# A change to a kernel

A Trainium2 kernel in Tile for eight cores. Each change is traced through the code before it is run; then its result is given, and at the end why.

## The inputs

From the reference program:

~~~python
D_MODEL = 1024
BATCH = 1
SEQ = 256
DEPTH = 1
DEC_BATCH = 1
DEC_SEQ = 2048
PAST_LEN = 128
GRID_W = 64
WIN_ROWS = 8
WIN_COLS = 16
NA_HEADS = 8
NA_HEAD_DIM = D_MODEL // 16
NA_WIDTH = NA_HEADS * NA_HEAD_DIM
F_GROUPS = 8
F_GROUP_DIM = D_MODEL // 16
F_WIDTH = F_GROUPS * F_GROUP_DIM
MIX_WIDTH = NA_WIDTH + F_WIDTH
IN_WIDTH = 4 * NA_WIDTH + 2 * F_WIDTH
Q_BLOCK_COLS = 16
N_COL_BLOCKS = GRID_W // Q_BLOCK_COLS
K_SLAB_COLS = 2 * Q_BLOCK_COLS
RMS_EPS = 1e-6
NEG_INF = -1e30
kernel_name = 'hybrid_na_fourier_encoder'
_drawn_inputs = setup_float32
def setup_float32(seed: int = 0) -> dict:
    key = jax.random.key(0)
    ks = jax.random.split(key, 12)
    f32 = jnp.float32
    nrm = lambda k, shp: jax.random.normal(k, shp, f32)
    return {
        'x_prompt': nrm(ks[0], (BATCH, SEQ, D_MODEL)),
        'x_sample': nrm(ks[1], (DEC_BATCH, DEC_SEQ, D_MODEL)),
        'w_in': nrm(ks[2], (DEPTH, D_MODEL, IN_WIDTH)) * D_MODEL ** -0.5,
        'rpb': nrm(ks[3], (DEPTH, NA_HEADS, 2 * WIN_ROWS - 1, 2 * WIN_COLS - 1)) * 0.5,
        'w_fourier': nrm(ks[4], (DEPTH, F_WIDTH, F_WIDTH)) * F_WIDTH ** -0.5,
        'b_fourier': nrm(ks[5], (DEPTH, F_WIDTH)) * 0.01,
        'g_pre': 1.0 + 0.1 * nrm(ks[6], (DEPTH, D_MODEL)),
        'g_na': 1.0 + 0.1 * nrm(ks[7], (DEPTH, NA_WIDTH)),
        'g_f': 1.0 + 0.1 * nrm(ks[8], (DEPTH, F_WIDTH)),
        'w_out': nrm(ks[9], (DEPTH, MIX_WIDTH, D_MODEL)) * MIX_WIDTH ** -0.5,
        'g_post': 1.0 + 0.1 * nrm(ks[10], (DEPTH, D_MODEL)),
    }
def setup_float32(seed=0):
    import zlib
    import numpy as np
    out = dict(_drawn_inputs(seed))
    spreads = {}
    factors = {'b_fourier': 7.811}
    for name, (base, spread) in spreads.items():
        noise = np.random.default_rng([zlib.crc32(name.encode()), seed]).standard_normal(out[name].shape)
        drawn = base * np.exp(spread * noise) if base else spread * noise
        out[name] = __import__('jax').numpy.asarray(drawn.astype(out[name].dtype))
    for name, factor in factors.items():
        out[name] = (out[name] * factor).astype(out[name].dtype)
    return out
def setup_inputs():
    return {k: jnp.asarray(v).astype(jnp.bfloat16) for k, v in setup_float32(0).items()}
~~~

## The kernel

This version passes the check below.

~~~python
import contextlib
import numpy as np
import ml_dtypes
from concourse import mybir
import concourse.bass as bass
from concourse.libnrt import get_dma_mask_from_physical, logical_to_physical_core_id
BF = mybir.dt.bfloat16
F32 = mybir.dt.float32
ALU = mybir.AluOpType
ACTF = mybir.ActivationFunctionType
EPS = 1e-6
BIG = 1e30
NWARM = 14
SW, SWP = 64, 128
NPA, NPP = 23 * SW, 7 * SWP
def input_shard_spec():
    c = ("core_a", "core_b", "hbm")
    return {
        "x_prompt": (None, c, None),
        "x_sample": (None, c, None),
        "rpb": (None, c, None, None),
    }
def phys_of(arm, r):
    lg = arm.logical - arm.logical % 8 + r
    return logical_to_physical_core_id(lg, 0, trn_type="TRN2")
def bf(a):
    return np.ascontiguousarray(a).astype(ml_dtypes.bfloat16)
def make_consts():
    c = np.arange(64)
    ang = 2 * np.pi * np.outer(c, c) / 64
    C, S = np.cos(ang), np.sin(ang)
    perm = np.array([4 * (n % 16) + n // 16 for n in range(64)])
    ch = np.zeros((128, 64))
    chan = np.zeros((16, 4), int)
    for i in range(16):
        for sl in range(2):
            t = 4 * i + 2 * sl
            if sl == 0 and i == 15:
                ch[:64, t], ch[:64, t + 1] = C[perm, 32], C[perm, 0]
                chan[i, 0], chan[i, 1] = 32, 0
            else:
                s_ = 2 * i + 2 if sl == 0 else 2 * i + 1
                ch[:64, t], ch[:64, t + 1] = C[perm, s_], S[perm, s_]
                chan[i, 2 * sl], chan[i, 2 * sl + 1] = s_, 64 - s_
    cp = np.array([chan[n % 16, n // 16] for n in range(64)])
    sc = 1.0 / np.sqrt(256 * 64)
    chp = np.zeros((128, 256))
    chp[:64] = np.concatenate([C[:, cp], S[:, cp], -S[:, cp], -C[:, cp]], 1)[perm] * sc
    k1 = np.arange(128)[None, :]
    s_ = np.arange(128)
    n1p = np.arange(128)[:, None]
    n1s = (s_ // 16 * 16 + s_ % 4 * 4 + s_ // 4 % 4)[:, None]
    G = np.zeros((128, 18, 2, 128))
    for n2 in range(18):
        if n2 < 16:
            a = 2 * np.pi * ((k1 * (16 * n1s + n2)) % 2048) / 2048
        else:
            a = 2 * np.pi * ((k1 * (2 * n1p + n2 - 16)) % 256) / 256
        G[:, n2, 0] = np.cos(a)
        G[:, n2, 1] = np.sin(a)
    W2 = np.zeros((2, 16, 2, 2, 2, 8, 2, 2, 2))
    for n2 in range(16):
        for k2 in range(16):
            a = 2 * np.pi * ((n2 * k2) % 16) / 16
            co, si = np.cos(a), np.sin(a)
            for last in range(2):
                for sl in range(2):
                    w = W2[last, n2, :, sl, :, k2 // 2, sl, :, k2 % 2]
                    if last and sl == 0:
                        w[0, 0, 0] = w[0, 1, 1] = co
                        w[1, 0, 0] = w[1, 1, 1] = -si
                    else:
                        w[0, 0, :] = co
                        w[1, 0, :] = -si
                        w[0, 1, 0], w[0, 1, 1] = -si, si
                        w[1, 1, 0], w[1, 1, 1] = -co, co
    W2 = W2.reshape(2, 128, 64) / np.sqrt(2048 * 64)
    ka = np.zeros((64, 8, 288))
    for R in range(8):
        for f in range(256):
            ka[(4 * R + f % 4) % 16, R, f] = 1
            ka[16 + f // 4 % 32, R, f] = 1
        for f in range(32):
            ka[R % 2 * 32 + f, R, 256 + f] = 1
    qa = np.zeros((64, 18, 128))
    inside = lambda start, n, m: [(start + d) % m for d in range(n)]
    for p in range(128):
        for j in range(4):
            for i in range(4):
                gr, qc = 8 * i + p // 64 * 4 + p % 4, 16 * j + p // 4 % 16
                qa[:48, 4 * j + i, p] = BIG
                qa[inside(min(max(gr - 4, 0), 24), 8, 16), 4 * j + i, p] = 0
                qa[[16 + m for m in inside(min(max(qc - 8, 0), 48), 16, 32)], 4 * j + i, p] = 0
        for a in range(2):
            ws = min(max(p % 64 - 8, 0), 48)
            qa[:, 16 + a, p] = BIG
            qa[ws:ws + 16, 16 + a, p] = 0
    small = np.concatenate([ch, chp, W2[0], W2[1], np.ones((128, 4))], 1)
    r = np.arange(128)
    mm = np.concatenate([r[:, None] % w == r[None, :] % w for w in (32, 64)], 1).astype(np.float32)
    return bf(np.eye(128)), bf(small), bf(G.reshape(128, 18 * 2 * 128)), mm, bf(ka.reshape(64, -1)), bf(qa.reshape(64, -1))
def kernel(tc, ins, outs):
    nc = tc.nc
    G8 = [list(range(8))]
    id_np, small_np, G_np, mm_np, ka_np, qa_np = make_consts()
    id_d = nc.inline_tensor(id_np, name="c_id")
    small_d = nc.inline_tensor(small_np, name="c_small")
    G_d = nc.inline_tensor(G_np, name="c_G")
    mm_d = nc.inline_tensor(mm_np, name="c_mm")
    ka_d = nc.inline_tensor(ka_np, name="c_ka")
    qa_d = nc.inline_tensor(qa_np, name="c_qa")
    NS = small_np.shape[1]
    xs, xp = ins["x_sample"][0], ins["x_prompt"][0]
    w_in = ins["w_in"][0]
    wov = ins["w_out"][0]
    padd = nc.dram_tensor("padd", [16 * (NPA + 1)], BF)
    paddP = nc.dram_tensor("paddP", [64 * (NPP + 1)], BF)
    ET = mybir.EngineType
    BQ, BK, BV, BZA, BU, BZF = 0, 512, 1024, 1536, 2048, 2560
    V, S, P, T = nc.vector, nc.scalar, nc.gpsimd, nc.tensor
    with contextlib.ExitStack() as st:
        pool = st.enter_context(tc.sbuf_pool(name="sb", bufs=1))
        wpool = st.enter_context(tc.sbuf_pool(name="wp", bufs=1))
        rot = st.enter_context(tc.sbuf_pool(name="rot", bufs=2))
        rot3 = st.enter_context(tc.sbuf_pool(name="rot3", bufs=3))
        pj_pool = st.enter_context(tc.psum_pool(name="pj", bufs=3))
        qk_pool = st.enter_context(tc.psum_pool(name="qk", bufs=2))
        py_pool = st.enter_context(tc.psum_pool(name="py", bufs=3))
        pj = lambda: pj_pool.tile([128, 512], F32, name="pj")
        py = lambda: py_pool.tile([128, 512], F32, name="py")
        nbank = [0]
        def bank():
            nbank[0] += 1
            return (pj, qk)[nbank[0] // 2 % 2]()
        qk = lambda: qk_pool.tile([128, 512], F32, name="qk")
        st.enter_context(tc.manual_schedule(engines={ET.PE, ET.Activation, ET.DVE, ET.Pool, ET.SP}))
        def sbt(shape, dt, name):
            return pool.tile(shape, dt, name=name)
        idt = sbt([128, 128], BF, "idt")
        ident = idt[:]
        small = sbt([128, NS], BF, "small")
        xn = sbt([128, 2, 1024], BF, "xn")
        xpn = sbt([32, 1024], BF, "xpn")
        rp = sbt([64, 465], BF, "rp")
        vt = sbt([16, 128], BF, "vt")
        gna = sbt([128, 4], BF, "gna")
        wuk, wqv = (wpool.tile([128, 16, 512], BF, name=n) for n in ("wuk", "wqv"))
        W = {BU: wuk[:, 0:8], BK: wuk[:, 8:16], BQ: wqv[:, 0:8], BV: wqv[:, 8:16]}
        W.update({b_: wpool.tile([128, 8, 512], BF, name=f"w{b_}")[:] for b_ in (BZA, BZF)})
        Gs = wpool.tile([128, 18, 2, 128], BF, name="Gs")
        wf = sbt([128, 4, 512], BF, "wf")
        wo = sbt([128, 8, 1024], BF, "wo")
        gpost = sbt([128, 512], BF, "gpost")
        xr = sbt([128, 4, 512], BF, "xr")
        gpostP = sbt([128, 256], BF, "gpostP")
        xrP = sbt([128, 256], BF, "xrP")
        mm_ = sbt([128, 256], F32, "mm_")
        chC, chP, W2, W2l = small[:, 0:64], small[:, 64:320], small[:, 320:384], small[:, 384:448]
        ones = small[:, 448:449]
        hT = sbt([128, 8, 288], BF, "hT")
        src = {t: sbt([128, 4, 288], BF, "s_" + t) for t in "kqv"}
        su, sup = sbt([128, 4, 256], BF, "su"), sbt([128, 4, 32], BF, "sup")
        kd, qd, vd = (sbt([128, 8, 288], BF, "d_" + t) for t in "kqv")
        q2 = sbt([128, 18, 128], BF, "q2")
        vp = sbt([128, 256], BF, "vp")
        us = wpool.tile([128, 8, 256], BF, name="us")
        up = sbt([128, 8, 32], BF, "up")
        zs = sbt([128, 8, 288], BF, "zs")
        vecs = sbt([128, 16], F32, "vecs")
        halfg = sbt([128, 8], F32, "halfg")
        nhalf = sbt([128, 1], F32, "nhalf")
        yT = sbt([64, 4, 8, 64], BF, "yT")
        yTP = sbt([64, 8, 32], BF, "yTP")
        yf_src = sbt([64, 16, 128], BF, "yf_src")
        yfP_src = sbt([64, 256], BF, "yfP_src")
        fx = sbt([128, 4, 256], BF, "fx")
        fxP = sbt([128, 4, 32], BF, "fxP")
        ya = sbt([128, 4, 4, 64], BF, "ya")
        yaP = sbt([128, 4, 32], BF, "yaP")
        pad = sbt([64, NPA + NPP], BF, "pad")
        raw = sbt([128, 16, SW], BF, "raw")
        raw2 = sbt([128, 4, 48, 4], BF, "raw2")
        rawP = sbt([128, 6, SWP], BF, "rawP")
        vS = sbt([128, 34, 64], BF, "vS")
        ssx = sbt([128, 4], F32, "ssx")
        inv = sbt([128, 4], F32, "inv")
        xsc = wpool.tile([128, 3, 1024], BF, name="xsc")
        warm = sbt([128, 512], BF, "warm")
        nc.sync.dma_start(out=xpn[:], in_=xp)
        for h in range(2):
            nc.sync.dma_start(out=xn[:, h], in_=xs.rearrange("(r h c) d -> h c r d", r=4, h=2)[h])
        nc.sync.dma_start(out=idt[:], in_=id_d[:])
        hold = [None]
        def load(out, in_):
            d = nc.sync.dma_start(out=out, in_=in_)
            if hold[0] is not None:
                tc.add_manual_dep(d.ins, hold[0].ins.name, mybir.DependencyInfo(mybir.DependencyClass.Sync, mybir.DependencyReason.DATA), reason="let the exchange go first")
                hold[0] = None
            return d
        def load_w(base, k0=0, k1=8):
            load(W[base][:, k0:k1], w_in.rearrange("(k p) n -> p k n", p=128)[:, k0:k1, base:base + 512])
        load_w(BU, 0, 4)
        nc.sync.dma_start(out=vt[0:8], in_=ins["g_pre"][0].rearrange("(k p) -> k p", p=128))
        nc.sync.dma_start(out=vt[8:12], in_=ins["b_fourier"][0].rearrange("(k p) -> k p", p=128))
        nc.sync.dma_start(out=vt[12:16], in_=ins["g_f"][0].rearrange("(k p) -> k p", p=128))
        load_w(BU, 4, 8)
        load_w(BK)
        nc.sync.dma_start(out=rp[:], in_=ins["rpb"][0].rearrange("a b c -> a (b c)").to_broadcast([64, 465]))
        load_w(BQ)
        nc.sync.dma_start(out=gna[:], in_=ins["g_na"][0].rearrange("(q j) -> q j", j=4))
        V.memset(warm[:], 0.0)
        actw = sbt([128, 1], F32, "actw")
        S.activation(out=actw[:], in_=warm[:, 0:1], func=ACTF.Exp)
        V.memset(nhalf[:], -0.5)
        P.memset(pad[:], 0.0)
        wps = py()
        for i in range(NWARM):
            T.matmul(wps[:], lhsT=warm[:, 0:128], rhs=warm[:], start=True, stop=True)
        def rsqrt(out, ss, n, Pn=128):
            t = rot3.tile([128, 1], F32, name="rs_t")
            V.tensor_scalar(out=t[:Pn], in0=ss, scalar1=1.0 / n, scalar2=EPS, op0=ALU.mult, op1=ALU.add)
            P.tensor_tensor(out=out, in0=t[:Pn], in1=nhalf[:Pn], op=ALU.pow)
        xt = [(xn[:, 0], 128), (xn[:, 1], 128), (xpn[:], 32)]
        ssh = sbt([128, 4], F32, "ssh")
        def rms(i):
            xa, Pn = xt[i]
            S.activation(out=xsc[:Pn, i, 0:512], in_=xa[:, 0:512], func=ACTF.Square, scale=1.0 / 32, accum_out=ssx[:Pn, i:i + 1])
            V.tensor_tensor_reduce(out=xsc[:Pn, i, 512:1024], in0=xa[:, 512:1024], in1=xa[:, 512:1024], scale=1.0 / 1024, scalar=EPS, op0=ALU.mult, op1=ALU.add, accum_out=ssh[:Pn, i:i + 1])
            P.tensor_tensor(out=ssx[:Pn, i:i + 1], in0=ssx[:Pn, i:i + 1], in1=ssh[:Pn, i:i + 1], op=ALU.add)
            P.tensor_tensor(out=inv[:Pn, i:i + 1], in0=ssx[:Pn, i:i + 1], in1=nhalf[:Pn], op=ALU.pow)
        for i in (2, 0, 1):
            rms(i)
        pv = qk()[:].bitcast(BF)
        phs = [pj()[:].bitcast(BF) for _ in range(3)]
        def xscale(i):
            xa, Pn = xt[i]
            V.tensor_scalar(out=xsc[:Pn, i], in0=xa, scalar1=inv[:Pn, i:i + 1], scalar2=None, op0=ALU.mult)
            for k in range(8):
                ph = phs[k // 3]
                o = (k % 3) * 288 + 128 * i
                T.transpose(ph[:, o:o + Pn], xsc[:Pn, i, k * 128:(k + 1) * 128], ident[:Pn, :Pn])
        xscale(0)
        xscale(2)
        T.transpose(pv[:, 0:16], vt[:], ident[0:16, 0:16])
        xscale(1)
        V.tensor_copy(out=vecs[:], in_=pv[:, 0:16])
        for k in range(8):
            pin = phs[k // 3][:, (k % 3) * 288:(k % 3 + 1) * 288]
            if k % 5 in (1, 3):
                S.activation(out=hT[:, k], in_=pin, func=ACTF.Copy, scale=vecs[:, k:k + 1])
            else:
                V.tensor_scalar(out=hT[:, k], in0=pin, scalar1=vecs[:, k:k + 1], scalar2=None, op0=ALU.mult)
        rpv = rp[:].rearrange("p (a b) -> p a b", b=31)
        V.tensor_scalar(out=pad[:, 0:NPA].rearrange("p (a b) -> p a b", b=SW)[:, 4:19, 16:47], in0=rpv, scalar1=-1.0, scalar2=None, op0=ALU.mult)
        V.tensor_scalar(out=pad[:, NPA:].rearrange("p (a b) -> p a b", b=SWP)[:, :, 48:79], in0=rpv[:, 4:11], scalar1=-1.0, scalar2=None, op0=ALU.mult)
        def loads_bias():
            load(padd[:].rearrange("(q n) -> q n", q=16)[:, 0:NPA], pad[0:16, 0:NPA])
            load(paddP[:].rearrange("(q n) -> q n", q=64)[:, 0:NPP], pad[:, NPA:])
            load(small[:], small_d[:])
            load_w(BV)
        def loads_raw():
            rawf = raw[:].rearrange("p a b -> p (a b)")[:, 0:15 * SW + 48]
            for R2 in range(2):
                load(rawf[64 * R2:64 * R2 + 64], bass.AP(padd, (7 - 4 * R2) * SW + 15, [[NPA, 16], [-SW, 4], [1, 15 * SW + 48]]))
            rawPf = rawP[:].rearrange("p a b -> p (a b)")[:, 0:5 * SWP + 64]
            for rr in range(2):
                load(rawPf[64 * rr:64 * rr + 64], bass.AP(paddP, (1 - rr) * SWP + 63, [[NPP, 64], [1, 5 * SWP + 64]]))
        def loads_G():
            load(Gs[:].rearrange("p a b c -> p (a b c)"), G_d[:])
        def loads_aug():
            load(kd[64:128].rearrange("p a b -> p (a b)"), ka_d[:])
            load(q2[64:128].rearrange("p a b -> p (a b)"), qa_d[:])
        def loads_zw():
            load_w(BZF)
            load_w(BZA)
            wfv = ins["w_fourier"][0].rearrange("(R c) n -> R c n", R=8)
            load(wf[:, 0], wfv[:, 2:33:2])
            load(wf[:, 1], wfv[:, 62:30:-2])
            load(wf[:, 2], wfv[:, 1:32:2])
            load(wf[:, 3], wfv[:, 63:32:-2])
            load(wf[15:128:16, 1], wfv[:, 0])
        def loads_out():
            load(wo[:, 4:8], wov[512:1024].rearrange("(k p) n -> p k n", p=128))
            load(wo[:, 0:4], wov[0:512].rearrange("(q j) n -> q j n", j=4))
            load(mm_[:], mm_d[:])
            for n in range(2):
                load(gpost[64 * n:64 * n + 64], ins["g_post"][:, 512 * n:512 * n + 512].to_broadcast([64, 512]))
                for r in range(4):
                    load(xr[64 * n + 16 * r:64 * n + 16 * r + 16], xs.rearrange("(r j c) d -> r c j d", r=4, j=4)[r, :, :, 512 * n:512 * n + 512])
            for g in range(4):
                load(gpostP[32 * g:32 * g + 32], ins["g_post"][:, 256 * g:256 * g + 256].to_broadcast([32, 256]))
                load(xrP[32 * g:32 * g + 32], xp[:, 256 * g:256 * g + 256])
        ev_n = [0]
        def evac(out, in_, scale=None):
            ev_n[0] += 1
            if ev_n[0] % 2:
                if scale is None:
                    V.tensor_copy(out=out, in_=in_)
                else:
                    V.tensor_scalar(out=out, in0=in_, scalar1=scale, scalar2=None, op0=ALU.mult)
            else:
                S.activation(out=out, in_=in_, func=ACTF.Copy, scale=1.0 if scale is None else scale)
        def reuse(name, shape=(128, 8, 512)):
            t = wpool.tile(list(shape), BF, name=name)
            return t[:].rearrange("p a b -> p (a b)")
        shared = [kd[:], qd[:], vd[:], us[:], up[:], fx[:], fxP[:]]
        with tc.collective(replica_groups=G8, shared_outs=shared, sems=7) as cc:
            def send(n, out, in_, pat, **kw):
                inc = cc.remote_dma_broadcast_einops(out, in_, remote_sem=cc.sems[n], rearrange=pat, **kw)
                hold[0] = cc.last_trigger
                cc.wait_inc(cc.sems[n], inc, acquire=[out])
            PAT = "R (S p) j f -> S (j p) R f"
            def proj(t, base, k_outer=False):
                if k_outer:
                    ps = [qk(), qk(), py(), py()]
                    for k in range(8):
                        for j in range(4):
                            T.matmul(ps[j][:, 0:288], lhsT=W[base][:, k, j:512:4], rhs=hT[:, k], start=(k == 0), stop=(k == 7))
                    for j in range(4):
                        evac(su[:, j].rearrange("p (a r b) -> p a b r", a=4, r=4), ps[j][:, 0:256].rearrange("p (a b r) -> p a b r", a=4, r=4))
                    for j in range(4):
                        evac(sup[:, j], ps[j][:, 256:288])
                else:
                    for j in range(4):
                        p = bank()
                        for k in range(8):
                            T.matmul(p[:, 0:288], lhsT=W[base][:, k, j:512:4], rhs=hT[:, k], start=(k == 0), stop=(k == 7))
                        evac(src[t][:, j], p[:, 0:288], -0.125 if t == "q" else None)
            loads_bias()
            loads_raw()
            loads_G()
            loads_aug()
            proj("u", BU, True)
            send(0, us[0:64], su[:], PAT, sizes={"S": 8})
            send(1, up[0:64], sup[:], PAT, sizes={"S": 8})
            P.memset(vd[64:128], 0.0)
            proj("k", BK)
            send(2, kd[0:64], src["k"][:], PAT, sizes={"S": 8})
            proj("q", BQ)
            send(3, qd[0:64], src["q"][:], PAT, sizes={"S": 8})
            P.tensor_copy(out=raw2[:].rearrange("p a t r -> p a r t"), in_=raw[:].rearrange("p (a r) t -> p a r t", r=4)[:, :, :, 0:48])
            proj("v", BV)
            hold[0] = None
            send(4, vd[0:64], src["v"][:], PAT, sizes={"S": 8})
            loads_zw()
            loads_out()
            P.tensor_copy(out=q2[0:64, 16:18].rearrange("p a (s f) -> p (a s) f", f=32), in_=qd[0:64, :, 256:288])
            for j in range(4):
                P.tensor_copy(out=q2[0:64, 4 * j:4 * j + 4].rearrange("p i (s f) -> p (i s) f", f=64), in_=qd[0:64, :, 64 * j:64 * j + 64])
            abyy = reuse("wuk", (128, 16, 512))
            AB = abyy[:, 0:1024].rearrange("p (a b) -> p a b", b=64)
            ABP = sbt([128, 2, 256], BF, "ABP")
            yy = abyy[:, 4096:8192]
            Yt = yy[:, 0:2048].rearrange("p (i n r c) -> p i n r c", i=16, n=16, r=2)
            YT = yy[:, 2048:4096].rearrange("p (a b) -> p a b", b=128)
            usf = us[:].rearrange("p a b -> p (a b)")
            upf = up[:].rearrange("p a b -> p (a b)")
            for g in range(2):
                p = bank()
                for e in range(8):
                    n2 = 8 * g + e
                    T.matmul(p[:, 64 * e:64 * e + 64], lhsT=usf[0:64, n2:2048:16], rhs=chC[0:64], start=True, stop=True)
                evac(AB[:, 8 * g:8 * g + 8], p[:].rearrange("p (a b) -> p a b", a=8))
            p = bank()
            for e in range(2):
                T.matmul(p[:, 256 * e:256 * e + 256], lhsT=upf[0:64, e:256:2], rhs=chP[0:64], start=True, stop=True)
            evac(ABP[:], p[:].rearrange("p (a b) -> p a b", a=2))
            for g in range(4):
                p = bank()
                for e in range(4):
                    n2 = 4 * g + e
                    o = p[:, 128 * e:128 * e + 128]
                    T.matmul(o[:, 0:64], lhsT=Gs[:, n2, 0], rhs=AB[:, n2], start=True, stop=True)
                    T.matmul(o[:, 64:128], lhsT=Gs[:, n2, 1], rhs=AB[:, n2], start=True, stop=True)
                pin = p[:].rearrange("p (n i c) -> p n i c", n=8, i=16)
                o = Yt[:, :, 4 * g:4 * g + 4].rearrange("p i n r c -> p (n r) i c")
                evac(o, pin)
            p = bank()
            o = p[0:64, 0:256]
            A0, B0, mB0 = ABP[:, 0, 0:64], ABP[:, 0, 64:128], ABP[:, 0, 128:192]
            A1, B1, mB1, mA1 = (ABP[:, 1, 64 * i:64 * i + 64] for i in range(4))
            for e, (la, lb) in enumerate(((A1, mB1), (mA1, B1))):
                for i, (l, g_) in enumerate(((A0, Gs[:, 16, 0]), (mB0, Gs[:, 16, 1]), (la, Gs[:, 17, 0]), (lb, Gs[:, 17, 1]))):
                    T.matmul(o[:, 128 * e:128 * e + 128], lhsT=l, rhs=g_, start=(i == 0), stop=(i == 3))
            evac(yfP_src[:], o)
            for g in range(2):
                p = bank()[:].bitcast(BF)
                for i in range(8):
                    T.transpose(p[:, 128 * i:128 * i + 128], Yt[:, 8 * g + i].rearrange("p a b c -> p (a b c)"), ident)
                evac(YT[:, 8 * g:8 * g + 8], p[:].rearrange("p (a b) -> p a b", b=128))
            for g in range(4):
                p = bank()
                ne = 4 if g < 3 else 3
                T.matmul(p[0:64, 0:128 * ne], lhsT=W2, rhs=YT[:, 4 * g:4 * g + ne], start=True, stop=True)
                if g == 3:
                    T.matmul(p[0:64, 384:512], lhsT=W2l, rhs=YT[:, 15], start=True, stop=True)
                evac(yf_src[:, 4 * g:4 * g + 4], p[0:64].rearrange("p (a b) -> p a b", b=128))
            send(5, fx[:].rearrange("p a b -> p (a b)").rearrange("p (a b) -> p a b", b=128), yf_src[:], "R (S j) i f -> S (R i) j f", sizes={"S": 8})
            send(6, fxP[:], yfP_src[:].rearrange("p (S f) -> p S f", S=8), "R (j p) S f -> S (R p) j f", sizes={"j": 4})
        CS = (0, 8, 24, 32)
        def vprompt():
            p = pj()[:].bitcast(BF)
            for a in range(2):
                T.matmul(p[:, 64 * a:64 * a + 64], lhsT=vp[:, 128 * a:128 * a + 128], rhs=ident[:, 0:64], is_transpose=True)
            V.tensor_copy(out=vS[:, 32:34, 0:64], in_=p[:, 0:128].rearrange("p (a b) -> p a b", b=64))
        vsp = {}
        def vs_pe(j):
            p = vsp[j] = pj()[:].bitcast(BF)
            for R in range(8):
                T.matmul(p[:, 64 * R:64 * R + 64], lhsT=vd[:, R, 4 * CS[j]:4 * CS[j] + 128], rhs=ident[:, 0:64], is_transpose=True)
        def vs_ev(j):
            S.activation(out=vS[:, 8 * j:8 * j + 8, 0:64], in_=vsp[j][:, 0:512].rearrange("p (a b) -> p a b", b=64), func=ACTF.Copy)
        rcs = [reuse(n, (128, 16, 512)).rearrange("p (r n) -> p r n", r=8) for n in ("wuk", "wqv")]
        rcP = reuse("us", (128, 8, 256)).rearrange("p (r n) -> p r n", r=8)
        def slot(c, r):
            if c == 4:
                return rcP[:, r]
            return rcs[c // 2][64 * (c % 2):64 * (c % 2) + 64, r]
        mine = [sbt([128, 512], BF, f"fin{c}") for c in range(4)] + [sbt([128, 256], BF, "finP")]
        ofs = reuse("xsc", (128, 3, 1024))
        of = [ofs[:, 512 * c:512 * c + 512] for c in range(4)] + [sbt([128, 256], F32, "ofP")[:]]
        inf = sbt([128, 5], F32, "inf")
        mf = sbt([128, 4, 288], BF, "mf")
        sqf = sbt([128, 4, 288], BF, "sqf")
        o1 = outs[1][0].rearrange("(R r j c) d -> j r c R d", R=8, r=4, j=4)
        o1own = outs[1][0].rearrange("(R r j c) d -> R j r c d", R=8, r=4, j=4)[0]
        o0 = outs[0][0].rearrange("(R t) (g n) -> g t R n", R=8, g=4)
        with tc.collective(replica_groups=G8, shared_outs=[ya[:], yaP[:], rcP] + rcs, sems=11) as cc:
            def send(n, out, in_, pat, **kw):
                inc = cc.remote_dma_broadcast_einops(out, in_, remote_sem=cc.sems[n], rearrange=pat, **kw)
                cc.wait_inc(cc.sems[n], inc, acquire=[out])
            def gather(c):
                per = 16 if c == 4 else 32
                for arm in tc.SwitchCoreId([ET.Pool], n=128):
                    r = arm.logical % 8
                    me, t = phys_of(arm, r), phys_of(arm, 0)
                    m = get_dma_mask_from_physical(me, t)
                    kw = dict(remote_sem=cc.sems[5 + c], local_sem=cc.sems[10], pid=t % 8, routing_id=arm.pa.rid, dma_engine_mask=m)
                    if c == 4:
                        cc.remote_dma(slot(c, r), mine[c][:], **kw)
                    elif r != 0:
                        for n in range(2):
                            cc.remote_dma(slot(c, r)[:, 512 * n:512 * n + 512], mine[c][64 * n:64 * n + 64], **kw)
                    if c == 3:
                        cc.wait_inc(cc.sems[10], (9 if r else 1) * bin(m).count("1"), acquire_for_writing=[t_[:] for t_ in mine], block_collective=True)
                    if r == 0:
                        cc.wait_inc(cc.sems[5 + c], (4 if c == 4 else 3) * per + 4 * per // 2, acquire=[slot(c, q) for q in range(0 if c == 4 else 1, 8)])
                for arm in tc.SwitchCoreId([ET.SP], n=128):
                    if arm.logical % 8 == 0:
                        if c < 4:
                            for n in range(2):
                                nc.sync.dma_start(out=o1own[c, :, :, 512 * n:512 * n + 512], in_=mine[c][64 * n:64 * n + 64])
                        for r in range(4):
                            if c == 4:
                                nc.sync.dma_start(out=o0[r], in_=rcP[32 * r:32 * r + 32])
                            else:
                                h = 64 * (c % 2) + 16 * r
                                nc.sync.dma_start(out=o1[c, r, :, 1:8], in_=rcs[c // 2][h:h + 16, 1:8])
            tiles = [("p", 0), ("p", 1)] + [("s", j, i) for j in range(4) for i in range(4)]
            NB = 3
            Pt = [sbt([128, 512], BF, f"P{i}") for i in range(NB)]
            state = {}
            def s_qk(i):
                t = tiles[i]
                ps = qk()
                if t[0] == "s":
                    _, j, ii = t
                    a, b = max(2 * ii - 1, 0), min(2 * ii + 3, 8)
                    ch0, t0 = (1 if ii == 0 else 0), (16, 8, 8, 0)[j]
                    n = 128 * (b - a)
                    bias = raw2[:, ch0:ch0 + b - a, t0:t0 + 32].rearrange("p a t r -> p a (t r)")
                    T.matmul(ps[:, 0:n], lhsT=q2[:, 4 * j + ii], rhs=kd[:, a:b, 4 * CS[j]:4 * CS[j] + 128], start=True, stop=True)
                    vsl = [8 * j + R for R in range(a, b)]
                    w = 128
                else:
                    n, w = 256, 64
                    bias = rawP[:, 2 - 2 * t[1]:6 - 2 * t[1], 0:64]
                    T.matmul(ps[:, 0:n], lhsT=q2[:, 16 + t[1]], rhs=kd[:, :, 256:288], start=True, stop=True)
                    vsl = [32, 33]
                state[i] = dict(n=n, vsl=vsl, ps=ps, bias=bias, w=w)
            def s_min(i):
                d = state[i]
                n, w, ps, bias = d["n"], d["w"], d["ps"], d["bias"]
                Lt = rot.tile([128, 512], F32, name="Lt")
                mn = rot3.tile([128, 1], F32, name="mn")
                g3 = lambda x: x[:, 0:n].rearrange("p (a b) -> p a b", b=w)
                V.tensor_tensor_reduce(out=g3(Lt), in0=g3(ps), in1=bias, scale=1.0, scalar=3e38, op0=ALU.add, op1=ALU.min, accum_out=mn[:])
                d.update(Lt=Lt, mn=mn)
            def s_exp(i):
                d = state[i]
                n = d["n"]
                rs = rot.tile([128, 1], F32, name="rs")
                S.activation(out=Pt[i % NB][:, 0:n], in_=d["Lt"][:, 0:n], func=ACTF.Exp, bias=d["mn"][:], scale=-1.0, accum_out=rs[:])
                d["rs"] = rs
            def s_norm(i, between):
                d = state[i]
                rr = rot.tile([128, 1], F32, name="rr")
                V.reciprocal(out=rr[:], in_=d["rs"][:])
                between()
                dg = d["dg"] = rot3.tile([128, 128], BF, name="dg")
                V.tensor_scalar(out=dg[:], in0=ident, scalar1=rr[:], scalar2=None, op0=ALU.mult)
            def s_pt(i):
                d = state[i]
                d["py"] = py()
                p = d["py"]
                for m in range(len(d["vsl"])):
                    T.matmul(p[:, 128 * m:128 * m + 128], lhsT=Pt[i % NB][:, 128 * m:128 * m + 128], rhs=d["dg"][:], start=True, stop=True)
                PT = d["PT"] = rot3.tile([128, 512], BF, name="PT")
                S.activation(out=PT[:, 0:d["n"]], in_=p[:, 0:d["n"]], func=ACTF.Copy)
            def s_pv(i):
                for x in (0, 1):
                    state[i - 1 + x]["y"] = state[i]["py"][64 * x:64 * x + 64, 0:128]
                for m in range(4):
                    for x in (0, 1):
                        d = state[i - 1 + x]
                        if m < len(d["vsl"]):
                            T.matmul(d["y"], lhsT=vS[:, d["vsl"][m]], rhs=d["PT"][:, 128 * m:128 * m + 128], start=(m == 0), stop=(m == len(d["vsl"]) - 1), tile_position=(0, 64 * x))
            def s_y(i):
                t, y = tiles[i], state[i]["y"]
                if t[0] == "s":
                    o = yT[:, t[1], 2 * t[2]:2 * t[2] + 2].rearrange("p a b -> p (a b)")
                else:
                    o = yTP[:, 4 * t[1]:4 * t[1] + 4].rearrange("p a b -> p (a b)")
                V.tensor_copy(out=o, in_=y)
                PA = "R (j p) S f -> S (R p) j f"
                if i == 1:
                    send(4, yaP[:], yTP[:], PA, sizes={"j": 4})
                elif t[0] == "s" and t[2] == 3:
                    send(t[1], ya[:, t[1]], yT[:, t[1]], PA, sizes={"j": 4})
            fd = {}
            def z_pe(m):
                p = fd["z", m] = pj()
                for k in range(8):
                    lw = W[BZA][:, k, m:512:4] if m < 4 else W[BZF][:, k, 128 * (m - 4):128 * (m - 4) + 128]
                    T.matmul(p[:, 0:288], lhsT=lw, rhs=hT[:, k], start=(k == 0), stop=(k == 7))
            def z_ev(m):
                p = fd["z", m]
                th = rot.tile([128, 288], BF, name="th")
                sg = rot.tile([128, 288], BF, name="sg")
                S.activation(out=th[:], in_=p[:, 0:288], func=ACTF.Tanh, scale=0.5)
                V.scalar_tensor_tensor(out=sg[:], in0=th[:], scalar=1.0, in1=p[:, 0:288], op0=ALU.add, op1=ALU.mult)
                g = halfg[:, 4 + m:5 + m] if m < 4 else halfg[:, m - 4:m - 3]
                if m < 4:
                    P.tensor_scalar(out=zs[:, m], in0=sg[:], scalar1=g, scalar2=None, op0=ALU.mult)
                else:
                    P.tensor_scalar(out=zs[:, m, 0:256].rearrange("p (a r c) -> p a r c", a=4, r=4), in0=sg[:, 0:256].rearrange("p (a c r) -> p a r c", a=4, r=4), scalar1=g, scalar2=None, op0=ALU.mult)
                    P.tensor_scalar(out=zs[:, m, 256:288], in0=sg[:, 256:288], scalar1=g, scalar2=None, op0=ALU.mult)
            def yf_pe(m):
                p = fd["f", m] = pj()
                for j in range(4):
                    T.matmul(p[:, 0:256], lhsT=wf[:, j, 128 * m:128 * m + 128], rhs=fx[:, j].rearrange("p (r a c) -> p a r c", r=4, a=4), start=(j == 0), stop=(j == 3))
                for j in range(4):
                    T.matmul(p[:, 256:288], lhsT=wf[:, j, 128 * m:128 * m + 128], rhs=fxP[:, j], start=(j == 0), stop=(j == 3))
            def yf_ev(m):
                p = fd["f", m]
                bfv = vecs[:, 8 + m:9 + m]
                V.scalar_tensor_tensor(out=mf[:, m], in0=p[:, 0:288], scalar=bfv, in1=zs[:, 4 + m], op0=ALU.add, op1=ALU.mult)
            def yf_late(m):
                S.activation(out=sqf[:, m], in_=fd["f", m][:, 0:288], func=ACTF.Square, bias=vecs[:, 8 + m:9 + m])
            def grp(c):
                return (4, 32, 256) if c == 4 else (2, 64, 512)
            def tok(t, j, c):
                return t[:, j, 256:288] if c == 4 else t[:, j, 64 * c:64 * c + 64]
            def mm_tok(p, lh, rhs, c, js=range(4)):
                G, nt, _ = grp(c)
                for j in js:
                    for g in range(G):
                        T.matmul(p[nt * g:nt * g + nt], lhsT=lh(j), rhs=rhs(j, g), start=(j == 0), stop=(j == 3), tile_position=(0, nt * g))
            def rs_n(out, in_, n):
                w = in_.shape[-1]
                t = rot3.tile([128, w], F32, name=f"rs{w}")
                V.tensor_scalar(out=t[:], in0=in_, scalar1=1.0 / n, scalar2=EPS, op0=ALU.mult, op1=ALU.add)
                P.tensor_tensor(out=out, in0=t[:], in1=nhalf[:].to_broadcast([128, w]), op=ALU.pow)
            def os_pe():
                p = fd["os"] = pj()
                for c in range(5):
                    mm_tok(p[:, c:c + 1], lambda j: tok(sqf, j, c), lambda j, g: ones, c)
            def os_ev():
                rs_n(inf[:], fd["os"][:, 0:5], 512)
            def of_pe(c, js=range(4)):
                w = grp(c)[2]
                if 0 in js:
                    fd["of", c] = pj()
                p = fd["of", c]
                mm_tok(p[:, 0:w], lambda j: tok(mf, j, c), lambda j, g: wo[:, 4 + j, w * g:w * g + w], c, js)
            def of_ev(c):
                w = grp(c)[2]
                S.activation(out=of[c], in_=fd["of", c][:, 0:w], func=ACTF.Copy, scale=inf[:, c:c + 1])
            fs = {}
            def fb(c):
                nt = grp(c)[1]
                sqa = rot3.tile([128, 4, 64], BF, name="sqa")
                ma = rot3.tile([128, 4, 64], BF, name="ma")
                fs[c] = dict(sq=sqa[:, :, 0:nt], ma=ma[:, :, 0:nt], ya=yaP[:] if c == 4 else ya[:, c])
                fq(c)
            def rc(t, c):
                return t if c == 4 else t.rearrange("p j (r c) -> p j c r", r=4)
            def cr(t, c):
                return t if c == 4 else t.rearrange("p j (c r) -> p j c r", r=4)
            def fa(c):
                d = fs[c]
                zv = zs[:, 0:4, 256:288] if c == 4 else zs[:, 0:4, 64 * c:64 * c + 64]
                V.tensor_tensor(out=rc(d["ma"], c), in0=cr(d["ya"], c), in1=cr(zv, c), op=ALU.mult)
            def fq(c):
                if c in (2, 3):
                    S.activation(out=rc(fs[c]["sq"], c), in_=cr(fs[c]["ya"], c), func=ACTF.Square)
                else:
                    P.tensor_tensor(out=rc(fs[c]["sq"], c), in0=cr(fs[c]["ya"], c), in1=cr(fs[c]["ya"], c), op=ALU.mult)
            def fs_pe(c):
                p = fs[c]["ps"] = (qk if c in (2, 3) else pj)()
                mm_tok(p[:, 0:1], lambda j: fs[c]["sq"][:, j], lambda j, g: ones, c)
                fs[c]["ina"] = rot.tile([128, 1], F32, name="ina")
            def fs_ev(c):
                rs_n(fs[c]["ina"][:], fs[c]["ps"][:, 0:1], 512)
            def fm_pe(c):
                w = grp(c)[2]
                p = fs[c]["pm"] = pj()
                mm_tok(p[:, 0:w], lambda j: fs[c]["ma"][:, j], lambda j, g: wo[:, j, w * g:w * g + w], c)
            def fm_o(c):
                d = fs[c]
                w = grp(c)[2]
                o = d["o"] = rot.tile([128, 512], F32, name="o")[:, 0:w]
                d["junk"] = rot.tile([128, 512], BF, name="junk")[:, 0:w]
                d["ss"] = rot.tile([128, 1], F32, name="ss")
                V.scalar_tensor_tensor(out=o, in0=d["pm"][:, 0:w], scalar=d["ina"][:], in1=of[c], op0=ALU.mult, op1=ALU.add)
            def fm_op(c, eng):
                d = fs[c]
                d["op"] = rot.tile([128, 512], F32, name="op")[:, 0:grp(c)[2]]
                eng.tensor_tensor(out=d["op"], in0=d["o"], in1=gpostP[:] if c == 4 else gpost[:], op=ALU.mult)
            def fm_ev(c):
                fm_o(c)
                fm_op(c, P)
            def fm_late(c):
                d = fs[c]
                h = 288 if c == 3 else grp(c)[2]
                S.activation(out=d["junk"][:, 0:h], in_=d["o"][:, 0:h], func=ACTF.Square, accum_out=d["ss"][:])
                if c == 3:
                    d["ss2"] = rot.tile([128, 1], F32, name="ss2")
                    V.tensor_tensor_reduce(out=d["junk"][:, h:512], in0=d["o"][:, h:512], in1=d["o"][:, h:512], scale=1.0, scalar=0.0, op0=ALU.mult, op1=ALU.add, accum_out=d["ss2"][:])
            def fr_bank(c):
                fs[c]["pr"] = (qk if c in (2, 3, 4) else pj)()
            def fr_pe(c):
                if "pr" not in fs[c]:
                    fr_bank(c)
                p = fs[c]["pr"]
                parts = ["ss", "ss2"] if c == 3 else ["ss"]
                for n in parts:
                    T.matmul(p[:, 0:1], lhsT=mm_[:, 0:128] if c == 4 else mm_[:, 128:256], rhs=fs[c][n][:], start=(n == "ss"), stop=(n == parts[-1]))
            def fr_ev(c):
                fs[c]["ino"] = rot.tile([128, 1], F32, name="ino")
                rs_n(fs[c]["ino"][:], fs[c]["pr"][:, 0:1], 1024)
            def fo(c):
                d = fs[c]
                V.scalar_tensor_tensor(out=mine[c][:], in0=d["op"], scalar=d["ino"][:], in1=xrP[:] if c == 4 else xr[:, c], op0=ALU.mult, op1=ALU.add)
                gather(c)
            V.tensor_scalar(out=halfg[:, 0:4], in0=vecs[:, 12:16], scalar1=0.5, scalar2=None, op0=ALU.mult)
            V.tensor_scalar(out=halfg[:, 4:8], in0=gna[:], scalar1=0.5, scalar2=None, op0=ALU.mult)
            nop = lambda *a: None
            FL = {"ra": (fr_bank, nop, nop), "z": (z_pe, z_ev, nop), "yf": (yf_pe, yf_ev, yf_late), "os": (os_pe, os_ev, nop), "of": (of_pe, nop, of_ev), "fq": (nop, fb, nop), "fa": (nop, fa, nop), "fs": (fs_pe, fs_ev, nop), "fm": (fm_pe, fm_ev, fm_late), "fr": (fr_pe, fr_ev, nop), "fo": (nop, fo, nop), "vs": (vs_pe, nop, vs_ev)}
            plan = """z4|z5|z6|z7|yf0|yf1 vs1|yf2|yf3 vs2|fq4 z0|z1 os|fq0 z2 vs3 fs4|z3 fs0|fa0 fa4 of0|fm0 fq1|fa1 ra0 of1 fr0|fs1 fo0 fm1|of4 fr1"""
            sched = {}
            for i, fl in enumerate(plan.split("|")):
                sched[i] = [(f.rstrip("01234567"), *(int(c) for c in f[-1:] if c.isdigit())) for f in fl.split()]
            NT = len(tiles)
            s_qk(0)
            for i in range(len(sched)):
                if i == 2:
                    V.tensor_copy(out=vp[:].rearrange("p (s f) -> p s f", f=32), in_=vd[:, :, 256:288])
                def ys():
                    if 0 <= i - 4 < NT and i % 2:
                        s_y(i - 5)
                        s_y(i - 4)
                if 0 <= i - 2 < NT:
                    s_norm(i - 2, ys)
                else:
                    ys()
                if i < NT:
                    s_min(i)
                post = sched.get(i - 1, [])
                for f in sorted(post, key=lambda f: f[0] == "fm"):
                    FL[f[0]][1](*f[1:])
                if 0 <= i - 1 < NT:
                    s_exp(i - 1)
                if 0 <= i - 3 < NT and i % 2 == 0:
                    s_pv(i - 3)
                for f in post:
                    if f[0] == "of":
                        of_ev(*f[1:])
                if 0 <= i - 2 < NT:
                    s_pt(i - 2)
                for f in post:
                    if f[0] != "of":
                        FL[f[0]][2](*f[1:])
                if i == 2:
                    vprompt()
                    vs_pe(0)
                    vs_ev(0)
                if i + 1 < NT:
                    s_qk(i + 1)
                for f in sched.get(i, []):
                    FL[f[0]][0](*f[1:])
            def warm_pe(n):
                p = py()
                for _ in range(n):
                    T.matmul(p[:], lhsT=warm[:, 0:128], rhs=warm[:], start=True, stop=True)
            s_norm(15, lambda: (s_y(12), s_y(13)))
            s_min(17)
            fr_ev(1)
            s_exp(16)
            s_exp(17)
            s_pt(15)
            of_ev(4)
            fm_pe(4)
            s_norm(16, nop)
            s_pt(16)
            of_pe(2, (0,))
            s_norm(17, nop)
            fb(2)
            s_pt(17)
            of_pe(2, (1,))
            fo(1)
            fm_o(4)
            fa(2)
            s_pv(15)
            of_pe(2, (2,))
            fs_pe(2)
            of_pe(2, (3,))
            fm_late(4)
            fm_op(4, P)
            s_y(14)
            s_y(15)
            fs_ev(2)
            s_pv(17)
            s_y(16)
            s_y(17)
            fm_pe(2)
            of_pe(3, (0,))
            fr_pe(4)
            of_pe(3, (1, 2, 3))
            of_ev(2)
            fm_o(2)
            fr_ev(4)
            fm_op(2, V)
            fm_late(2)
            warm_pe(1)
            fr_pe(2)
            warm_pe(1)
            fr_ev(2)
            fo(4)
            fb(3)
            fa(3)
            of_ev(3)
            fs_pe(3)
            fm_pe(3)
            fs_ev(3)
            fo(2)
            fm_o(3)
            fm_late(3)
            fm_op(3, P)
            fr_pe(3)
            fr_ev(3)
            fo(3)
~~~

## The check

Each version is built for the chip and then run in the instruction-level simulator with its race detector on. The run must end, and the outputs must be finite and agree with the reference within bounds. A version can fail by a data race, a semaphore race, a deadlock, NaN or inf, wrong values, a read of memory that it has not written, or a refusal by the build. The simulator fills memory that was never written with NaN and refuses most reads of bytes that still belong to an earlier tile. Tile gives a tile its slot at its first write; tiles of one tag take their slots in the order in which the code first writes them, while other ready work may be reordered; a deadlock over slots is found when the kernel is built. The race detector takes semaphore waits and drains, with what follows from them, as order. Queue order serves between TensorE's matmuls and transposes, except in the row-tile case below; on another engine it does not order a compute instruction's write after an earlier compute instruction's read, whatever the distance. It also counts as data races, when nothing orders them, two engines on one PSUM bank and 32-partition quadrant, reads included; two matmuls from different row tiles of one tiling mode into one bank and quadrant; and two Pool instructions in which different Q7 cores both read or both write the same 16 partitions, the cores being counted from each operand's start partition. A wait on an engine's compute instruction covers its earlier compute instructions. Most reads of SBUF or PSUM bytes last written under another tensor's name are refused, padding included.

## Change 1, to the kernel above

~~~diff
--- before.py
+++ after.py
@@ -10,7 +10,7 @@
 ACTF = mybir.ActivationFunctionType
 EPS = 1e-6
 BIG = 1e30
-NWARM = 14
+NWARM = 11
 SW, SWP = 64, 128
 NPA, NPP = 23 * SW, 7 * SWP
 def input_shard_spec():
@@ -142,7 +142,8 @@
         xn = sbt([128, 2, 1024], BF, "xn")
         xpn = sbt([32, 1024], BF, "xpn")
         rp = sbt([64, 465], BF, "rp")
-        vt = sbt([16, 128], BF, "vt")
+        vt, vt2 = sbt([8, 128], BF, "vt"), sbt([8, 128], BF, "vt2")
+        epst = sbt([128, 1], F32, "epst")
         gna = sbt([128, 4], BF, "gna")
         wuk, wqv = (wpool.tile([128, 16, 512], BF, name=n) for n in ("wuk", "wqv"))
         W = {BU: wuk[:, 0:8], BK: wuk[:, 8:16], BQ: wqv[:, 0:8], BV: wqv[:, 8:16]}
@@ -186,6 +187,7 @@
         inv = sbt([128, 4], F32, "inv")
         xsc = wpool.tile([128, 3, 1024], BF, name="xsc")
         warm = sbt([128, 512], BF, "warm")
+        nc.scalar.dma_start(out=vt[:], in_=ins["g_pre"][0].rearrange("(k p) -> k p", p=128))
         nc.sync.dma_start(out=xpn[:], in_=xp)
         for h in range(2):
             nc.sync.dma_start(out=xn[:, h], in_=xs.rearrange("(r h c) d -> h c r d", r=4, h=2)[h])
@@ -200,17 +202,17 @@
         def load_w(base, k0=0, k1=8):
             load(W[base][:, k0:k1], w_in.rearrange("(k p) n -> p k n", p=128)[:, k0:k1, base:base + 512])
         load_w(BU, 0, 4)
-        nc.sync.dma_start(out=vt[0:8], in_=ins["g_pre"][0].rearrange("(k p) -> k p", p=128))
-        nc.sync.dma_start(out=vt[8:12], in_=ins["b_fourier"][0].rearrange("(k p) -> k p", p=128))
-        nc.sync.dma_start(out=vt[12:16], in_=ins["g_f"][0].rearrange("(k p) -> k p", p=128))
+        nc.sync.dma_start(out=vt2[0:4], in_=ins["b_fourier"][0].rearrange("(k p) -> k p", p=128))
+        nc.sync.dma_start(out=vt2[4:8], in_=ins["g_f"][0].rearrange("(k p) -> k p", p=128))
         load_w(BU, 4, 8)
         load_w(BK)
         nc.sync.dma_start(out=rp[:], in_=ins["rpb"][0].rearrange("a b c -> a (b c)").to_broadcast([64, 465]))
         load_w(BQ)
         nc.sync.dma_start(out=gna[:], in_=ins["g_na"][0].rearrange("(q j) -> q j", j=4))
+        V.memset(epst[:], EPS)
         V.memset(warm[:], 0.0)
         actw = sbt([128, 1], F32, "actw")
-        S.activation(out=actw[:], in_=warm[:, 0:1], func=ACTF.Exp)
+        S.activation(out=actw[:], in_=epst[:], func=ACTF.Ln)
         V.memset(nhalf[:], -0.5)
         P.memset(pad[:], 0.0)
         wps = py()
@@ -226,10 +228,10 @@
             xa, Pn = xt[i]
             S.activation(out=xsc[:Pn, i, 0:512], in_=xa[:, 0:512], func=ACTF.Square, scale=1.0 / 32, accum_out=ssx[:Pn, i:i + 1])
             V.tensor_tensor_reduce(out=xsc[:Pn, i, 512:1024], in0=xa[:, 512:1024], in1=xa[:, 512:1024], scale=1.0 / 1024, scalar=EPS, op0=ALU.mult, op1=ALU.add, accum_out=ssh[:Pn, i:i + 1])
-            P.tensor_tensor(out=ssx[:Pn, i:i + 1], in0=ssx[:Pn, i:i + 1], in1=ssh[:Pn, i:i + 1], op=ALU.add)
-            P.tensor_tensor(out=inv[:Pn, i:i + 1], in0=ssx[:Pn, i:i + 1], in1=nhalf[:Pn], op=ALU.pow)
-        for i in (2, 0, 1):
-            rms(i)
+        def xinv(i):
+            Pn = xt[i][1]
+            S.activation(out=ssx[:Pn, i:i + 1], in_=ssx[:Pn, i:i + 1], func=ACTF.Ln, bias=ssh[:Pn, i:i + 1])
+            S.activation(out=inv[:Pn, i:i + 1], in_=ssx[:Pn, i:i + 1], func=ACTF.Exp, scale=-0.5)
         pv = qk()[:].bitcast(BF)
         phs = [pj()[:].bitcast(BF) for _ in range(3)]
         def xscale(i):
@@ -239,17 +241,24 @@
                 ph = phs[k // 3]
                 o = (k % 3) * 288 + 128 * i
                 T.transpose(ph[:, o:o + Pn], xsc[:Pn, i, k * 128:(k + 1) * 128], ident[:Pn, :Pn])
+        T.transpose(pv[:, 0:8], vt[:], ident[0:8, 0:8])
+        rms(2)
+        xinv(2)
+        rms(0)
+        xinv(0)
+        xscale(2)
+        rms(1)
+        xinv(1)
         xscale(0)
-        xscale(2)
-        T.transpose(pv[:, 0:16], vt[:], ident[0:16, 0:16])
+        V.tensor_copy(out=vecs[:, 0:8], in_=pv[:, 0:8])
         xscale(1)
-        V.tensor_copy(out=vecs[:], in_=pv[:, 0:16])
         for k in range(8):
             pin = phs[k // 3][:, (k % 3) * 288:(k % 3 + 1) * 288]
             if k % 5 in (1, 3):
                 S.activation(out=hT[:, k], in_=pin, func=ACTF.Copy, scale=vecs[:, k:k + 1])
             else:
                 V.tensor_scalar(out=hT[:, k], in0=pin, scalar1=vecs[:, k:k + 1], scalar2=None, op0=ALU.mult)
+        S.activation(out=actw[:], in_=epst[:], func=ACTF.Tanh)
         rpv = rp[:].rearrange("p (a b) -> p a b", b=31)
         V.tensor_scalar(out=pad[:, 0:NPA].rearrange("p (a b) -> p a b", b=SW)[:, 4:19, 16:47], in0=rpv, scalar1=-1.0, scalar2=None, op0=ALU.mult)
         V.tensor_scalar(out=pad[:, NPA:].rearrange("p (a b) -> p a b", b=SWP)[:, :, 48:79], in0=rpv[:, 4:11], scalar1=-1.0, scalar2=None, op0=ALU.mult)
@@ -331,6 +340,9 @@
             loads_G()
             loads_aug()
             proj("u", BU, True)
+            pv2 = bank()[:].bitcast(BF)
+            T.transpose(pv2[:, 0:8], vt2[:], ident[0:8, 0:8])
+            V.tensor_copy(out=vecs[:, 8:16], in_=pv2[:, 0:8])
             send(0, us[0:64], su[:], PAT, sizes={"S": 8})
             send(1, up[0:64], sup[:], PAT, sizes={"S": 8})
             P.memset(vd[64:128], 0.0)
@@ -632,23 +644,25 @@
                 fm_op(c, P)
             def fm_late(c):
                 d = fs[c]
-                h = 288 if c == 3 else grp(c)[2]
-                S.activation(out=d["junk"][:, 0:h], in_=d["o"][:, 0:h], func=ACTF.Square, accum_out=d["ss"][:])
                 if c == 3:
-                    d["ss2"] = rot.tile([128, 1], F32, name="ss2")
-                    V.tensor_tensor_reduce(out=d["junk"][:, h:512], in0=d["o"][:, h:512], in1=d["o"][:, h:512], scale=1.0, scalar=0.0, op0=ALU.mult, op1=ALU.add, accum_out=d["ss2"][:])
+                    V.tensor_tensor_reduce(out=d["junk"], in0=d["o"], in1=d["o"], scale=1.0, scalar=0.0, op0=ALU.mult, op1=ALU.add, accum_out=d["ss"][:])
+                else:
+                    S.activation(out=d["junk"], in_=d["o"], func=ACTF.Square, accum_out=d["ss"][:])
             def fr_bank(c):
                 fs[c]["pr"] = (qk if c in (2, 3, 4) else pj)()
             def fr_pe(c):
                 if "pr" not in fs[c]:
                     fr_bank(c)
                 p = fs[c]["pr"]
-                parts = ["ss", "ss2"] if c == 3 else ["ss"]
-                for n in parts:
-                    T.matmul(p[:, 0:1], lhsT=mm_[:, 0:128] if c == 4 else mm_[:, 128:256], rhs=fs[c][n][:], start=(n == "ss"), stop=(n == parts[-1]))
+                T.matmul(p[:, 0:1], lhsT=mm_[:, 0:128] if c == 4 else mm_[:, 128:256], rhs=fs[c]["ss"][:], start=True, stop=True)
             def fr_ev(c):
                 fs[c]["ino"] = rot.tile([128, 1], F32, name="ino")
-                rs_n(fs[c]["ino"][:], fs[c]["pr"][:, 0:1], 1024)
+                if c == 3:
+                    ln = rot.tile([128, 1], F32, name="ln")
+                    S.activation(out=ln[:], in_=fs[c]["pr"][:, 0:1], func=ACTF.Ln, scale=1.0 / 1024, bias=epst[:])
+                    S.activation(out=fs[c]["ino"][:], in_=ln[:], func=ACTF.Exp, scale=-0.5)
+                else:
+                    rs_n(fs[c]["ino"][:], fs[c]["pr"][:, 0:1], 1024)
             def fo(c):
                 d = fs[c]
                 V.scalar_tensor_tensor(out=mine[c][:], in0=d["op"], scalar=d["ino"][:], in1=xrP[:] if c == 4 else xr[:, c], op0=ALU.mult, op1=ALU.add)
@@ -738,6 +752,7 @@
             fr_pe(4)
             of_pe(3, (1, 2, 3))
             of_ev(2)
+            S.activation(out=actw[:], in_=epst[:], func=ACTF.Ln)
             fm_o(2)
             fr_ev(4)
             fm_op(2, V)
@@ -745,13 +760,14 @@
             warm_pe(1)
             fr_pe(2)
             warm_pe(1)
+            fb(3)
+            fa(3)
             fr_ev(2)
             fo(4)
-            fb(3)
-            fa(3)
             of_ev(3)
             fs_pe(3)
             fm_pe(3)
+            warm_pe(4)
             fs_ev(3)
             fo(2)
             fm_o(3)
~~~

### Trace

1. Hunks in order.
 - NWARM goes from 14 to 11.
 - `vt` becomes 8 rows; `vt2` (8×128 BF) and `epst` (128×1 F32) are new.
 - g_pre loads on the scalar queue; b_fourier and g_f load into `vt2`.
 - `epst` gets a memset. The dummy activation becomes Ln.
 - The two Pool ops of `rms` become `xinv` on ACT (Ln, then Exp).
 - The order of rms, xscale and the `vt` transpose changes; `vecs[:, 0:8]` is copied alone. A dummy Tanh follows hT.
 - After `proj("u")`, a `bank()` tile `pv2` fills `vecs[:, 8:16]`.
 - `fm_late(3)` becomes one V reduction, `fr_pe` one matmul, and `fr_ev(3)` Ln/Exp on ACT through a new tag `ln`.
 - The tail gains a dummy Ln, moves `fb(3)`/`fa(3)` ahead of `fr_ev(2)`/`fo(4)`, and adds `warm_pe(4)`.

2. Vector rows. Does `vecs` keep its meaning? Before: rows 0–7 g_pre, 8–11 b_fourier, 12–15 g_f. Now `vt2[0:4]` is b_fourier and `vt2[4:8]` g_f, transposed to columns 0–7 of `pv2` and copied to `vecs[:, 8:16]`. `yf_ev` reads 8+m and `halfg[:, 0:4]` reads 12:16, both after that copy in program order. hT reads columns 0–7, written by the earlier copy. All 16 columns have a writer before their readers.

3. Transposes of 8 rows: in [8,128], identity [8,8], out [128,8] bf16 in a bitcast bank. The PSUM page of the Trainium skill says 2-byte transposes write pairs as whole words; 8 is even, unit step, start 0, so every element lands in place. Only columns 0:8 are read back.

4. `xinv` arithmetic. Square with scale 1/32 accumulates the first half sum/1024 into ssx. The V reduction starts at EPS and adds the second half/1024 into ssh. Ln(1·ssx + ssh) is the log of mean square plus eps, and Exp(−0.5·) is its inverse root. The old Pool code computed (ssx+ssh)^−0.5, the same value. The bias is a [Pn,1] fp32 pointer, legal on ACT. The argument is near 1, so no inf.

5. Same-engine order inside `xinv`: Square's accumulator, then Ln in place on `ssx`, then Exp. ACT queue order alone would not make that read safe. These are pool tiles, so Tile tracks the RAW on `ssx` and emits the waits; no critical section is used. The ssh read crosses from DVE and is tracked likewise.

6. Start-up order, queue by queue.
 - ACT: DMA vt, dummy Ln, Sq2, Ln2, Exp2, Sq0, Ln0, Exp0, Sq1, Ln1, Exp1, hT parts, Tanh.
 - DVE: ttr2, ttr0, scale2, ttr1, scale0, vecs copy, scale1, hT parts.
 - PE: 11 warm matmuls, vt transpose, tiles 2, 0, 1.
 Scale2 waits Exp2, which waits ttr2, ahead of it on DVE. Scale0 waits Exp0, which needs ttr0, also ahead. Scale1 needs Exp1, needing ttr1. No edge points backwards. The dummy Ln needs the `epst` memset, which waits for nothing.

7. Do the phs banks suffer from tile 2 first? Columns are (k%3)·288+128i: tile 2 uses 256–287, tile 0 uses 0–127, tile 1 uses 128–255 of each third. Disjoint, 864 of 1024 bf16 columns. These bf16 transposes do not accumulate, so cleared bits are harmless, and hT reads after all three. Tile 2 with K=32 and tile 0 with K=128 both start at row 0.

8. `pv2` and banks. nbank=1 gives 1//2%2=0, pj. Then k takes 2,3 (qk) and 4,5 (pj), and so on; every bank tile is evacuated before the next call in code order. The three phs slots free after hT, and the pv qk slot frees after the vecs copy, which precedes the second `qk()` of `proj("u")`. The shift leaves no slot held.

9. `fm_late(3)`: V ttr over 512 columns with start value 0 gives all of the old ss+ss2. o, junk and ss have rot slots freed by c=4 work. `fr_pe` with start and stop both true overwrites its column; `pr` is written once per c. The block sum is the same.

10. `fr_ev(3)`: Ln(pr/1024 + epst), Exp(−0.5·) into `ino`. ACT may read PSUM; pr is a qk tile, the matmul wait is Tile's. `epst` was filled with EPS over 128 partitions. For `ino`, tiles 4 and 2 are consumed by `fo(4)` and `fo(2)`, both earlier. The removed rs_n work took no wait that others relied on.

11. Does moving `fa(3)` before `fo(4)` deadlock across cores? `fa(3)` needs ya[:,3] from all cores, sent by Pool at `s_y(17)`. On core 0 Pool first passes gather(1), which needs the other cores' gather(1); those precede their own `s_y(17)` and need no ya[3]. Then every core sends ya[3] before reaching gather(4), so DVE gets past `fa(3)` and gather(4) completes. Gather order stays 0,1,4,2,3 with the same counts.

12. Tail slots. sqa/ma(3) need one of three: users of 4 (`fs_pe(4)`, `fm_pe(4)`) and 0 are earlier. qk first writes: fs2, fr4, fr2, fs3, fr3. fr2 needs fs2 read by `fs_ev(2)`, earlier; fs3 needs fr4 read by `fr_ev(4)`, ahead of `fa(3)` on DVE; fr3 needs fr2 read by `fr_ev(2)`, which waits for `fr_pe(2)`, earlier on PE, and stands behind `fa(3)` on DVE (step 11). `warm_pe(4)` takes a py slot, whose last readers were `s_y(16)`/`s_y(17)`; the earlier warm tiles are never read.

13. Space, bytes per partition. Persistent and weight tiles as declared come to about 186,098. Large rot tags: Lt, o, op 4096 each, junk 2048, th and sg 1152 each, total 16,640. rot3: dg 768, PT 3072, sqa and ma 1536 each, total 6912. That is 209,650; scalar tiles at 32 B add near 930, padding some 50: about 210,630. Growth is vt2 256, epst 32, ln 64 less ss2 64, so 288, giving about 210,920 against about 208 KiB. It fits, with about 2 KB left.

14. Dummy activations write `actw`, which nobody reads; Ln(1e-6) is finite. The ScalarE page says the table load is put in before any function not in the active set, so alternating Ln, Exp and Tanh costs time only.

15. Weighing: no fault found. The riskiest new access is the moved `fa(3)`, closed by `send(t[1], ya[:, t[1]], ...)` in `s_y(17)` standing ahead of `fo(4)` on every core; next is the in-place Ln on `ssx`, ordered by Tile. The forecast is a pass, with residual risk in space and Ln/Exp accuracy.

Verdict before the run: it passes the check (chance of passing: 85 in 100).

### Result

The version passed the check.

## Why change 1 passed

A near version deadlocked:

~~~text
concourse.bass_interp.DeadlockException: Deadlock detected!
Tile qk_275 (needed by I-279, InstMatmult from kernel.py::327) is waiting for a slot of tag 'qk' (without tag= or offset=, a tile's tag is its name) of pool 'qk' (bufs=2); all of that tag's slots are held by qk_204, qk_274.
If the tiles on a line above must be live at the same time, raise bufs= for their tag or give some of them another tag.
Core 0, ins I-280, InstMatmult from kernel.py::327 deadlocked waiting for instruction I-279, InstMatmult from kernel.py::327 to start in instruction I-280
[cut]
~~~

From that version to this one:

~~~diff
--- before.py
+++ after.py
@@ -341,6 +341,7 @@
             loads_aug()
             proj("u", BU, True)
-            T.transpose(pv[:, 8:16], vt2[:], ident[0:8, 0:8])
-            V.tensor_copy(out=vecs[:, 8:16], in_=pv[:, 8:16])
+            pv2 = bank()[:].bitcast(BF)
+            T.transpose(pv2[:, 0:8], vt2[:], ident[0:8, 0:8])
+            V.tensor_copy(out=vecs[:, 8:16], in_=pv2[:, 0:8])
             send(0, us[0:64], su[:], PAT, sizes={"S": 8})
             send(1, up[0:64], sup[:], PAT, sizes={"S": 8})
~~~

The easiest place to break was the late transpose of `vt2`. `qk` has two slots (`bufs=2`), and `proj("u", BU, True)` takes both with `ps = [qk(), qk(), py(), py()]`. `pv` is also a `qk` tile.

In the near version, `pv[:, 8:16]` was still written and read after `proj`, so `pv` could not be released before then. The message says that `qk_275` waits while `qk_204` and `qk_274` hold all slots. Counted back from the diff's hunk header, line 327 is the matmul of the `k_outer` loop, and by then only `pv` and the first two entries of `ps` have come from `qk`. So `qk_204` is `pv`, and `qk_274` and `qk_275` are those two entries. The matmul needing `qk_275`, I-279, stands ahead of the late transpose on the PE queue, which `manual_schedule` keeps in code order. The slot thus waited for an instruction queued behind its own waiter.

Here the last access to `pv` is `V.tensor_copy(out=vecs[:, 0:8], in_=pv[:, 0:8])`, before `proj`, and it waits for nothing inside `proj`. The late transpose has its own tile, `pv2 = bank()[:].bitcast(BF)`. As the first `bank()` call, with `nbank[0]` at 1, it takes `pj`. The three `phs` tiles there have their last reads in the `hT` loop.

The rule is that a slot stays held until the tile's last access. It comes from the tile framework, and the message shows it at work.

The trace in hindsight. The forecast was right. Step 8 decided it: the `pv` slot frees at the early `vecs` copy, before the second `qk()` of `proj("u")`, and the first `bank()` gives `pj`.

Step 11 is false in "Pool first passes gather(1), which needs the other cores' gather(1)". In gather(1) `cc.wait_inc` does not itself stop Pool: in `gather`, `block_collective=True` stands in the `c == 3` branch alone. The conclusion survives, since `s_y(17)` precedes `fo(4)`.

Step 13's totals recount: 16,640, 6,912, and growth 256+32+64−64 = 288; its 186,098 and the scalar padding stay approximate. The pass settles the space doubt and the accuracy of Ln/Exp within the check's bounds in the simulator; nothing was run on the chip.

To carry over. When a use of a PSUM tile is moved later, check whether code in between takes all of that tag's slots on the same in-order queue; if it does, give the late use a fresh tile taken after that code, raise `bufs=` for the tag or give some of the tiles another tag.
